# A change to a kernel

A Trainium2 kernel in raw Bass. Each change is traced through the code before it is run; then its result is given, and at the end why.

## The inputs

From the reference program:

~~~python
D_MODEL = 1024
BATCH = 1
SEQ = 256
DEPTH = 2
GRID_W = 64
CTX_LEN = 256
N_MIXERS = 2
HEAD_DIM = 64
DA_HEADS = D_MODEL // (2 * HEAD_DIM)
NA_HEADS = D_MODEL // HEAD_DIM
NA_WIN_ROWS = 8
NA_WIN_COLS = 16
D_FF = ((8 * D_MODEL + 3 * 256 - 1) // (3 * 256)) * 256
ROPE_THETA = 10000.0
Q_BLOCK = 128
EPS = 1e-6
DEPTH_2 = 1
D_CONV = D_MODEL
CONV_WIDTH = 3
MLA_HEADS = 8
QK_NOPE = 128
QK_ROPE = 64
V_HEAD = 128
Q_LORA = 256
KV_LORA = 128
MEM_LEN = 256
MEM_HEADS = 4
MEM_HEAD_DIM = D_MODEL // MEM_HEADS
N_EXPERTS = 16
EXPERT_FF = 1024
CAPACITY_FACTOR = 2
IN_COLS = 3 * D_CONV + Q_LORA + KV_LORA + QK_ROPE + 2 * D_MODEL
_drawn_inputs = setup_inputs
def setup_inputs(seed=0):
    out = dict(first_inputs(seed))
    for name, value in second_inputs(seed + 1).items():
        if name != "x":
            out[name + "_2"] = value
    return out
def setup_inputs(seed=0):
    import zlib
    import numpy as np
    out = dict(_drawn_inputs(seed))
    spreads = {}
    factors = {'norm_mix': 2.88,
     'da_lambda_q1': 4.303,
     'da_lambda_k1': 8.0,
     'da_subln': 3.575,
     'na_rpb': 8.0,
     'norm_mix_g_2': 2.962,
     'conv_b_2': 5.307,
     'q_norm_g_2': 8.0,
     'kv_norm_g_2': 8.0,
     'b_gate_2': 5.979,
     'norm_mem_g_2': 8.0,
     'norm_memkv_g_2': 8.0,
     'norm_moe_g_2': 3.894,
     'norm_final_g_2': 2.828}
    for name, (base, spread) in spreads.items():
        noise = np.random.default_rng([zlib.crc32(name.encode()), seed]).standard_normal(out[name].shape)
        drawn = base * np.exp(spread * noise) if base else spread * noise
        out[name] = __import__('jax').numpy.asarray(drawn.astype(out[name].dtype))
    for name, factor in factors.items():
        out[name] = (out[name] * factor).astype(out[name].dtype)
    return out
~~~

## The kernel

This version passes the check below. Parts that the changes do not touch are left out, as marked.

~~~python
from contextlib import ExitStack
import itertools
import numpy as np
import concourse.bass as bass
from concourse import mybir
F32 = mybir.dt.float32
I32 = mybir.dt.int32
U32 = mybir.dt.uint32
ALU = mybir.AluOpType
ACT = mybir.ActivationFunctionType
AX = mybir.AxisListType
P = 128
D = 1024
KC = D // P
# ... lines 15 to 28 left out
NE = 16
CAP = 2 * LAT // NE
SLOTS = 8
EXPERT_SLOTS = 6
AHEAD = 1
BEHIND = 4
UNIT = KC * P
# ... lines 36 to 40 left out
FOURFOLD = 4 * UNIT
WIDE = FC // 2 * P
PLAIN, PLAIN_IN = 6, 2
# ... lines 44 to 82 left out
def plan():
    stages = [
        Stage("memk", ("memkv", 0), 8, 8, "D"),
# ... lines 86 to 89 left out
        Stage("wo0", ("wo0", 0), 4, 4, "D"), Stage("wo0h", ("wo0", 4), 4, 8, "D", halves=4),
        Stage("gu0", ("gu0", 0), 2 * FC, 2 * FC, "AD", plain=1),
        Stage("down0", ("down0", 0), 12, 6, "D", WIDE, paired=True),
        Stage("down0h", ("down0", 12), 4, 4, "D", WIDE, halves=2), Stage("v1", ("wqkv1", 16), 8, 8, "A", share=(4, 4), closes=(5, 7)),
        Stage("q1", ("wqkv1", 0), 8, 8, "A"), Stage("k1", ("wqkv1", 8), 8, 8, "AD"),
        Stage("wo1", ("wo1", 0), 8, 8, "D", skip=2),
        Stage("gu1p", ("gu1", 0), PLAIN, PLAIN, "D"), Stage("gu1", ("gu1", PLAIN), 2 * FC - PLAIN, 2 * FC - PLAIN, "AD", skip=2),
        Stage("down1", ("down1", 0), 16, 8, "D", WIDE, paired=True, skip=0),
        Stage("winq", ("win", 24), 3, 3, "D"), Stage("winp", ("win", 0), PLAIN_IN, PLAIN_IN, "D"),
        Stage("win", ("win", PLAIN_IN), 24 - PLAIN_IN, 24 - PLAIN_IN, "AD", skip=1),
        Stage("winr", ("win", 43), 1, 1, "D"), Stage("wing", ("win", 27), 16, 4, "D"),
        Stage("uq", ("uq", 0), 3, 12, "A", share=(4, 1)), Stage("uk", ("ukv", 0), 1, 8, "A", share=(8, 1)),
        Stage("uv", ("ukv", 1), 1, 4, "A", share=(4, 1)),
        Stage("pad", ("win", 43), 1, 0, "D"),
        Stage("conv", ("conv_out", 0), 8, 2, "D"), Stage("mla", ("mla_out", 0), 8, 2, "D"),
        Stage("mix", ("mix_out", 0), 8, 8, "D"),
        Stage("memq", ("memq", 0), 8, 8, "D"), Stage("memo", ("memo", 0), 8, 8, "D"),
        Stage("experts", None, 0, 0, "D"),
# ... lines 108 to 110 left out
    for s in stages:
        s.u0, s.c0, s.a0, s.d0, s.k0 = unit, chunk, a, d, k
# ... lines 113 to 121 left out
        a += {"A": s.chunks, "D": 0, "AD": s.chunks // 2}[s.owner]
        d += {"D": s.chunks, "A": 0, "AD": s.chunks // 2}[s.owner]
# ... lines 124 to 130 left out
        self.eng, self.sem, self.n = eng, sem, 0
# ... lines 132 to 135 left out
def diffusion_moe_kernel(nc, t, out):
    st = plan()
    ctx = ExitStack()
    with ctx:
        def sb(name, shape, dt=F32):
            return ctx.enter_context(nc.sbuf_tensor(name, shape, dt))
        def sem(name):
            return ctx.enter_context(nc.semaphore(name))
# ... lines 144 to 185 left out
        def mod_sums(group, part):
            at = aux[:, 6144:8192] if part else big[:, 7168:9216] if group == 3 else\
                (work if group else aux)[:, 2048:4096]
            return at.rearrange("p (c n) -> p c n", c=2)
# ... lines 190 to 194 left out
        down_sums = {n: [(k0, v.rearrange("p (k t) -> p k t", k=nk)) for k0, (v, nk) in
                         zip(itertools.accumulate([0] + [nk for _, nk in parts]), parts)] for n, parts in lists.items()}
# ... lines 197 to 285 left out
        expert_ring = [aux[:, 3072:7168]] + [ring_all[:, j * FOURFOLD:(j + 1) * FOURFOLD] for j in range(3)]\
            + [xn[:, :, :].rearrange("p k t -> p (k t)"), halves[:, :, :, :].rearrange("p a k t -> p (a k t)")]
        assert len(expert_ring) == EXPERT_SLOTS
        experts = {n: t[n].rearrange("(u a) p d -> u (a p d)", a=4).rearrange("u (p x) -> u p x", p=P)
                   for n in ("gate", "up", "down")}
# ... lines 291 to 304 left out
        grow = aux[:, 7168:8192]
# ... lines 306 to 326 left out
        s_eland = [sem(f"expert_unit_landed_{i}") for i in range(EXPERT_SLOTS)]
        s_efirst = [sem(f"first_expert_unit_landed_{i}") for i in range(EXPERT_SLOTS)]
        s_gate0 = sem("first_gate_unit_landed")
        s_gate1 = sem("second_gate_unit_landed")
        s_used = sem("unit_used")
# ... lines 332 to 334 left out
        s_grow = sem("final_weight_loaded")
# ... lines 336 to 405 left out
        s_tokd = sem("token_diagonals")
        s_tokr = sem("token_row_in_psum")
        s_psel = sem("choices_of_next_pair")
        s_gath = sem("tokens_of_next_pair")
        s_pair = sem("choice_of_pair")
        s_hturn = sem("expert_hidden_turned")
        s_hT = sem("expert_hidden_turned_in_sbuf")
        s_ye = sem("expert_out_in_sbuf")
        s_scat = sem("expert_out_scattered")
        s_ssq = sem("output_squares")
# ... lines 416 to 421 stand in the diff
        s_lscat = sem("blocks_of_last_pair_scattered")
        s_outr = sem("output_rstd")
        s_wout = sem("weighted_output_rows")
        s_out = sem("output_stored")
        c_dve = sem("vector_steps")
        norms = [
            ("nmem", memT, memG, KC, LAT, "memkv", 0, None),
            ("n0", hT, xn[:, :, :], KC, TOK, "mix0", 0, 0),
            ("suba", xn[:, 0:4, :], xn[:, 0:4, :], 4, TOK, "subln", 2, None),
            ("subb", xn[:, 4:8, :], xn[:, 4:8, :], 4, TOK, "subln", 2, None),
# ... lines 432 to 443 left out
        for n, (name, src, dst, nk, T, g, inv, m) in enumerate(norms):
# ... lines 445 to 450 left out
        MODS = [(0, 0), (0, 3), (1, 0), (1, 3)]
# ... lines 452 to 520 left out
        def later_done(s, m):
            if s.name in ("gu0", "gu1"):
                return s_late, m if s.name == "gu0" else FC + m
            return s_freeD, s.d0 + (m + 1) * (2 if s.owner == "D" else 1)
# ... lines 525 to 537 left out
        def _(sp):
            sp.dma_start(cols[:, :], t["cols"]).then_inc(s_mem, 16)
            sp.dma_start(memT, t["memT"]).then_inc(s_mem, 16)
            def stream(src, u0, off, n, width):
                full = n // SLOTS if n > 3 * SLOTS and u0 >= SLOTS else 0
                def load(i, j):
                    s = (u0 + j) % SLOTS
                    if u0 + j >= SLOTS or not isinstance(i, int):
                        sp.wait_ge(s_used, i * SLOTS + (u0 + j - SLOTS + 1))
# ... lines 547 to 553 left out
            def early_units(a, b):
                for j in range(a, b):
                    sp.dma_start(early[j], experts["down"][2 * (j % 2) + j // 2]).then_inc(s_early, 16)
            for s in st.values():
                if s.name == "memo":
                    sp.wait_ge(s_used, st["mix"].u0 + 8)
# ... lines 560 to 572 left out
            def second_gate_block(b):
                a = DOUBLE + 512 * b
                sp.dma_start(second_gate[b], experts["gate"][0][:, a:a + 512]).then_inc(s_gate1, 16)
            for b in range(3):
                second_gate_block(b)
            u0 = st["experts"].u0
            def half_of_first(n, h):
                part, j = divmod(n + AHEAD, 4)
                j = (0, 2, 3, 1)[j] if part == 0 else j
                cut = slice(DOUBLE * h, DOUBLE * h + DOUBLE)
                sp.dma_start(expert_ring[n][:, cut], experts[("gate", "up")[part]][2 * (j % 2) + j // 2][:, cut])\
# ... lines 584 to 587 left out
            for need, j in ring_needs:
                sp.wait_ge(s_used, need)
                half_of_first(1 + j // 2, j % 2)
            sp.wait_ge(s_part, NORM["nmoe"]["n"] + 1)
            sp.dma_start(first_gate, experts["gate"][0][:, 0:DOUBLE]).then_inc(s_gate0, 16)
# ... lines 593 to 599 left out
            def last_units(i, base, pair):
                rows = "p (a d) -> p a d"
                for h in range(2):
                    cut = slice(DOUBLE * h, DOUBLE * h + DOUBLE)
                    for e in range(2):
                        n = base + 8 + e
                        if h == 0:
                            sp.wait_ge(s_used, i * 12 + (u0 + n - EXPERT_SLOTS + 1))
                        sp.dma_start(expert_ring[n % EXPERT_SLOTS][:, cut],
                                     experts["down"][i * 4 + 4 * pair + 2 * e][:, cut])\
                          .then_inc(s_second if h else s_eland[n % EXPERT_SLOTS], 16)
                for e in range(2):
                    n = base + 10 + e
                    sp.wait_ge(s_used, i * 12 + (u0 + n - EXPERT_SLOTS + 1))
                    sp.dma_start(expert_ring[n % EXPERT_SLOTS][:, 0:DOUBLE],
                                 experts["down"][i * 4 + 4 * pair + 2 * e + 1][:, 0:DOUBLE]).then_inc(s_third, 16)
                for h in range(2):
                    for e in range(2):
                        n = base + 10 + e
                        half = slice(512 * h, 512 * h + 512)
                        sp.dma_start(expert_ring[n % EXPERT_SLOTS].rearrange(rows, a=4)[:, 2:4, half],
                                     experts["down"][i * 4 + 4 * pair + 2 * e + 1].rearrange(rows, a=4)[:, 2:4, half])\
                          .then_inc(s_llast if h else s_eland[n % EXPERT_SLOTS], 16)
            def pair_units(i, base, pair, parts, last=False):
# ... lines 624 to 630 stand in the diff
                        sp.dma_start(expert_ring[slot], experts[name][i * 4 + (4 * pair + 2 * (j % 2) + j // 2)])\
                          .then_inc(s_eland[slot], 16)
            pair_units(0, -AHEAD, 0, ("gate", "up"))
            with sp.Fori(0, NE // 2 - 2) as i:
                pair_units(i, 8 - AHEAD, 1, ("gate", "up", "down"))
            pair_units(NE // 2 - 2, 8 - AHEAD, 1, ("gate", "up", "down"), last=True)
            last_units(NE // 2 - 2, 8 - AHEAD, 1)
            for h in range(2):
                for q in range(2):
                    sp.wait_ge((s_resA, s_res)[q], h + 1)
# ... lines 641 to 644 left out
        def _(pool):
            pool.dma_start(lamv[:, :, :].rearrange("p a b -> p (a b)"),
                           bass.AP(t["lam"].tensor, 0, [[0, P], [1, 4 * HD]])).then_inc(s_lamin, 16)
# ... lines 648 to 650 left out
            for n in range(MOD_UNITS):
                (l, g), part, k = MOD_GROUPS[n // 16], n // 8 % 2, n % 8
# ... lines 653 to 656 left out
                pool.dma_start(mod_unit(n), t[f"ada{l}"][16 * g + 2 * k + part]).then_inc(s_mland[n % 3], 16)
            pool.wait_ge(s_mred, len(MOD_GROUPS))
            pool.wait_ge(s_used, st["down0h"].u0)
            table = HEADS * RPB_R * RPB_C
            pool.dma_start(rpb_copies, bass.AP(t["rpb"].tensor, 0, [[0, GRID_W], [1, table]])).then_inc(s_copies, 16)
            pool.wait_ge(s_copies, 16)
            for r in range(4):
                for rr in range(4):
                    o = 64 * (r % 2)
                    pool.dma_start(
                        bias[o:o + 64, r // 2, :, rr * GRID_W:(rr + 1) * GRID_W],
                        bass.AP(rpb_copies.tensor, (rr - r + 7) * RPB_C + 15,
                                [[table - 1, GRID_W], [RPB_R * RPB_C, HEADS], [1, GRID_W]])).then_inc(s_bias, 16)
            bias0 = COL["b_gate"][0]
            pool.dma_start(gate_row, bass.AP(t["cols"].tensor, bias0, [[1, 16], [NCOLS, P], [1, 1]]),
                           allow_slow_non_contiguous=True).then_inc(s_gcopy, 16)
            pool.wait_ge(s_gcopy, 16)
            pool.wait_ge(s_wide, st["down1"].chunks // 2)
            pool.dma_start(gate_bias, bass.AP(gate_row.tensor, 0, [[0, P], [1, 16 * P]])).then_inc(s_brow, 16)
            pool.wait_ge(s_ropeD, 8)
# ... lines 677 to 684 stand in the diff
                pe.wait_ge(s_land[(u0 + j) % SLOTS], i * (16 * per // SLOTS) + 16 * ((u0 + j) // SLOTS + 1))
            def slot(u0, j):
                return (u0 + j) % SLOTS
            def banks_read(s):
                if s.a0:
                    pe.wait_ge(s_freeA, s.a0)
                if s.d0:
                    pe.wait_ge(s_freeD, s.d0)
            def bank_free(s, i, c, per=0):
                if isinstance(i, int):
# ... lines 695 to 697 left out
                elif s.owner == "AD":
                    base, sm = (s.a0, s_freeA) if c % 2 == 0 else (s.d0, s_freeD)
                    pe.wait_ge(sm, i * (per // 2) + (base + c // 2 - 2 + 1))
# ... lines 701 to 706 left out
            def computed(s, c, mm):
                if s.raises(c)[0] == "used":
                    mm.then_inc(s_used, s.share[1])
                else:
                    mm.then_inc(s_chunk, 1)
            def rows(s, rhs, T, nk=KC, per_chunk=1, ready=None, between=None, straight=False):
# ... lines 713 to 716 left out
                def unit(i, j):
                    c, part = j // per_chunk, j % per_chunk
                    landed(s.u0, i, j)
                    if part == 0:
                        bank_free(s, i, c, SLOTS // per_chunk)
                    for k in range(kper):
                        kk = part * kper + k
                        if ready and j < per_chunk:
                            pe.wait_ge(ready[0], ready[1] + kk)
                        mm = pe.matmul(ps[:, bank(s, c), 0:T], ring[:, slot(s.u0, j), k * P:(k + 1) * P], rhs(kk),
                                       start=kk == 0, stop=kk == nk - 1)
                    mm.then_inc(s_used, 1)
# ... lines 729 to 738 left out
            def seven(s, ready=None, between=None, lead=True):
# ... lines 740 to 745 left out
                def parts(m):
                    b = pair_bank(s, m)
                    gate, up = ring[:, slot(s.u0, 2 * m), 0:UNIT], ring[:, slot(s.u0, 2 * m + 1), 0:UNIT]
                    return gate, up, ps[:, b, 0:LAT], ps[:, b + 1, 0:LAT], ps[:, b + 1, LAT:TOK], ps[:, b + 2, 0:LAT], \
                        ps[:, b + 2, LAT:TOK]
                def first(m):
                    gate, up, p1, p6, p7, p4, p5 = parts(m)
# ... lines 753 to 759 left out
                    for k in range(4):
                        if m == 0 and ready:
                            pe.wait_ge(ready[0], ready[1] + k)
                        mm = pe.matmul(p1, gate[:, k * P:(k + 1) * P], xn[:, k, 0:CTX], start=k == 0, stop=False,
                                       skip_group_check=True)
                    mm.then_inc(s_p1, 1)
                def second(m):
                    gate, up, p1, p6, p7, p4, p5 = parts(m)
                    pe.wait_ge(s_p1sb, order(s, m) + 1)
                    for k in range(4, KC):
                        if m == 0 and ready:
                            pe.wait_ge(ready[0], ready[1] + k)
                        mm = pe.matmul(p1, gate[:, k * P:(k + 1) * P], xn[:, k, 0:CTX], start=False, stop=k == KC - 1,
                                       skip_group_check=True)
                    mm.then_inc(s_p2, 1)
                def others(m):
                    gate, up, p1, p6, p7, p4, p5 = parts(m)
# ... lines 777 to 786 left out
                    product(m, p7, up[:, 0:512], lambda k: T3[:, k, :]).then_inc(s_pq, 1)
                    if m >= 2 + s.plain:
                        pe.wait_ge(*later_done(s, m - 2))
                    product(m, p4, up[:, 512:UNIT], lambda k: T4[:, k, :])
# ... lines 791 to 794 left out
                def last(m):
                    gate, up, p1, p6, p7, p4, p5 = parts(m)
# ... lines 797 to 801 left out
                    mm.then_inc(s_used, 2)
                def plain(at, unit, tokens, ready=None, middle=None):
                    landed(s.u0, 0, unit)
                    for k in range(KC):
# ... lines 806 to 809 left out
                        mm = pe.matmul(ps[:, at, tokens], ring[:, slot(s.u0, unit), k * P:(k + 1) * P],
                                       xn[:, k, tokens], start=k == 0, stop=k == KC - 1)
                    return mm
                if s.plain:
# ... lines 814 to 821 left out
                    plain(1, 1, late).then_inc(s_used, 2)
# ... lines 823 to 836 left out
            def seven_narrow(s, tokens, ready, clear, between=None):
# ... lines 838 to 845 left out
                def parts(m):
                    b = pair_bank(s, m)
                    gate, up = ring[:, slot(s.u0, 2 * m), 0:UNIT], ring[:, slot(s.u0, 2 * m + 1), 0:UNIT]
                    return gate, up, ps[:, b, 0:P], ps[:, b + 1, 0:P], ps[:, b + 1, P:LAT], ps[:, b + 2, 0:P], \
                        ps[:, b + 2, P:LAT]
                def first(m):
                    gate, up, p1, p6, p7, p4, p5 = parts(m)
# ... lines 853 to 857 left out
                    for k in range(4):
                        if m == 0:
                            pe.wait_ge(ready[0], ready[1] + k)
                        mm = pe.matmul(p1, gate[:, k * P:(k + 1) * P], tokens[:, k, early], start=k == 0, stop=False,
                                       skip_group_check=True)
                    mm.then_inc(s_p1, 1)
                def second(m):
                    gate, up, p1, p6, p7, p4, p5 = parts(m)
                    pe.wait_ge(s_p1sb, order(s, m) + 1)
                    for k in range(4, KC):
                        if m == 0:
                            pe.wait_ge(ready[0], ready[1] + k)
                        mm = pe.matmul(p1, gate[:, k * P:(k + 1) * P], tokens[:, k, early], start=False,
                                       stop=k == KC - 1, skip_group_check=True)
                    mm.then_inc(s_p2, 1)
                def others(m):
                    gate, up, p1, p6, p7, p4, p5 = parts(m)
# ... lines 875 to 883 left out
                    product(p7, up[:, 0:512], lambda k: T3[:, k // 2, k % 2, :]).then_inc(s_pq, 1)
                    if m >= 2:
                        pe.wait_ge(*later_done(s, m - 2))
                    product(p4, up[:, 512:UNIT], lambda k: T4[:, k // 2, k % 2, :])
                    product(p5, S1, lambda k: T1[:, k // 2, k % 2, :], first=False, last=False).then_inc(s_pq, 1)
                def last(m):
                    gate, up, p1, p6, p7, p4, p5 = parts(m)
                    S4 = weight_sums[s.name][m % 2][2]
                    pe.wait_ge(s_up, order(s, m) + 1)
                    product(p5, S4, lambda k: tokens[:, 4 + k, later], first=False).then_inc(s_used, 2)
# ... lines 894 to 906 left out
            def seven_down(s, between):
# ... lines 908 to 915 left out
                def unit(m, j):
                    return lambda k: ring[:, slot(s.u0, 4 * m + j), k * P:(k + 1) * P]
# ... lines 918 to 938 left out
                def others(m):
# ... lines 940 to 947 left out
                    product(ps[:, b + 2, LAT:TOK], sums("S4"), tokens_of(1, late), first=False).then_inc(s_used, 4)
# ... lines 949 to 965 left out
            def narrow_down(s, before):
# ... lines 967 to 976 left out
                def unit(m, j):
                    return lambda k: ring[:, slot(s.u0, 4 * m + j), k * P:(k + 1) * P]
# ... lines 979 to 993 left out
                def others(m):
# ... lines 995 to 1001 left out
                    product(ps[:, b + 1, 0:P], sums(S2), sums(T2)).then_inc(s_used, 1)
# ... lines 1003 to 1008 left out
                    product(ps[:, b + 2, 0:P], unit(m, 3), sums(T4)).then_inc(s_used, 3)
# ... lines 1010 to 1052 left out
            def tokens(s, lhs, order, after=None, inside=None):
                seen = -1
                for c, (g, q) in enumerate(order):
# ... lines 1056 to 1059 left out
                    s0 = slot(s.u0, 4 * g)
# ... lines 1061 to 1069 left out
            def norm_sums(name):
                N = NORM[name]
# ... lines 1072 to 1083 left out
            def norm_stat(name, src=stats):
                N = NORM[name]
# ... lines 1086 to 1091 left out
                else:
                    g = 32 * min(N["nk"], 4)
                    b, at = stat_at(name)
                    for q in range(at, at + nt):
                        mm = pe.matmul(ps[:, b, q:q + 1], src[0:g, (q - at) * P:(q - at + 1) * P], thirty[0:g, :], start=True,
# ... lines 1097 to 1109 left out
            def first_heads(s):
                def part(c, ks):
                    for k in ks:
# ... lines 1113 to 1115 left out
                        mm = pe.matmul(ps[:, bank(s, c), :], ring[:, slot(s.u0, c), k * P:(k + 1) * P], xn[:, k, :],
# ... lines 1117 to 1122 left out
                for c in range(4):
                    landed(s.u0, 0, c)
                    bank_free(s, 0, c)
                    part(c, range(4))
# ... lines 1127 to 1131 left out
                for c in range(4):
                    part(c, range(4, KC)).then_inc(s_used, 1)
            def halved(s, rhs, nk, between):
                n = s.halves
                parts = s.units // n
                for j in range(2 * n):
                    c = j % n
                    bank_free(s, 0, j)
                    for part in range(parts):
                        landed(s.u0, 0, c * parts + part)
                        for k in range(nk // parts):
                            kk = part * (nk // parts) + k
                            mm = pe.matmul(ps[:, bank(s, j), 0:LAT], ring[:, slot(s.u0, c * parts + part), k * P:(k + 1) * P],
                                           rhs(kk, j // n), start=kk == 0, stop=kk == nk - 1)
                        if j >= n:
                            mm.then_inc(s_used, 1)
                        elif part == parts - 1:
                            mm.then_inc(s_chunk, 1)
                        if (j, part) in between:
                            between[j, part]()
            def attention(name):
                a, b, _, _ = JOBS[name]
                def scores(j):
# ... lines 1155 to 1157 left out
                    for p in range(2):
                        for n, (l, r, o, w) in enumerate(J["scores"][p]):
# ... lines 1160 to 1162 left out
                def turn(j):
                    J, bf = jobs[j], j % 3
                    pe.wait_ge(s_prob, j + 1)
                    for g, blocks in enumerate(J["groups"]):
# ... lines 1167 to 1169 left out
                        for n, (p, k) in enumerate(blocks):
# ... lines 1171 to 1173 left out
                def values(j):
# ... lines 1175 to 1177 left out
                    for g, mms in enumerate(J["pv"]):
# ... lines 1179 to 1203 left out
            def rotate(c, pair, rot):
                if c >= 2:
                    pe.wait_ge(s_ropeD, c - 1 if c < 8 else 8)
                for n, a in enumerate(pair):
# ... lines 1208 to 1267 left out
            def groups_of_columns(first, last, between=None):
                def parts(G):
# ... lines 1270 to 1278 left out
                def start_block(G):
                    low, high, x, p1, p6, p7, p4, p5 = parts(G)
# ... lines 1281 to 1289 left out
                def end_block(G):
                    low, high, x, p1, p6, p7, p4, p5 = parts(G)
# ... lines 1292 to 1296 left out
                def sums(G):
                    low, high, x, p1, p6, p7, p4, p5 = parts(G)
# ... lines 1299 to 1317 left out
                def last_product_of(G):
                    low, high, x, p1, p6, p7, p4, p5 = parts(G)
                    S4 = group_weight_sums[G % 2][2]
                    pe.wait_ge(s_gup, G + 1)
                    for k in range(4):
                        mm = pe.matmul(p5, x(4 + k, 1), S4[:, k], start=False, stop=k == 3, skip_group_check=True)
                        if k == 0:
                            mm.then_inc(s_used, 2)
                        elif k == 2:
                            mm.then_inc(s_used, 2)
# ... lines 1328 to 1361 left out
            for name, mper, nk, rhs in small_rows:
                s = st[name]
                for c in range(s.chunks):
# ... lines 1365 to 1368 left out
                    for k in range(nk):
                        n = (c % mper) * nk + k
                        mm = pe.matmul(ps[:, bank(s, c), 0:LAT], ring[:, slot(s.u0, j), n * P:(n + 1) * P], rhs(k),
                                       start=k == 0, stop=k == nk - 1)
                    computed(s, c, mm)
            for c, pair in enumerate(([mq[:, 8, :], mq[:, 9, :]], [mq[:, 10, :], mq[:, 11, :]], [u[:, 43, :]])):
# ... lines 1375 to 1377 left out
            for c in range(4):
                bank_free(s, 0, c)
                computed(s, c, pe.matmul(ps[:, bank(s, c), 0:512], u[:, 26, (c // 2) * P:(c // 2 + 1) * P],
                                         ring[:, slot(s.u0, 0), (c % 2) * 512:(c % 2 + 1) * 512], start=True,
# ... lines 1382 to 1385 left out
            pe.transpose(ps[:, 6, 0:P], ident, ident).then_inc(s_used, 1)
# ... lines 1387 to 1420 left out
            N = NORM["nmoe"]
# ... lines 1422 to 1475 left out
            u0 = st["experts"].u0
# ... lines 1477 to 1484 left out
            def product(i, base, part, lhs, ahead=False, order=None):
                first, order = order == FIRST_GATE, order or (0, 1)
                for kk in order:
                    srcs = []
                    for e in range(2):
                        n = 3 * e - 1 if first and kk == 0 else e if first else base + 4 * part + 2 * kk + e
                        if ahead:
                            srcs.append(blocks(early[2 * kk + e]))
                        elif n < 0:
                            pe.wait_ge(s_gate0, 16)
                            pe.wait_ge(s_gate1, 64)
                            srcs.append(blocks(first_gate) + second_gate)
                        elif n < EXPERT_SLOTS and base < 0:
# ... lines 1498 to 1505 stand in the diff
                        for e in range(2):
                            for h in range(2):
                                o = 64 * e + 32 * h
                                mm = pe.matmul(ps[o:o + 32, (4, 5, 7)[part], :], lhs(k, e),
                                               srcs[e][2 * a + h], start=kk == order[0] and a == 0,
                                               stop=kk == order[-1] and a == 3)
                            if a == 3 and not ahead and not (first and kk == e == 0):
                                mm.then_inc(s_used, 1)
                return mm
            def gathered_tokens(k, e):
                return xe[:, k, e * CAP:(e + 1) * CAP]
            def pair_steps(i, pair, base, last=False, gated=False):
                if not gated:
                    pe.wait_ge(s_xe, i + (pair + 1))
                    product(i, base, 0, gathered_tokens, order=FIRST_GATE if pair == 0 else None)
# ... lines 1521 to 1523 left out
                product(i, base, 1, gathered_tokens)
# ... lines 1525 to 1532 left out
                if pair == 0:
                    pe.wait_ge(s_xe, 2)
                    product(0, base + PER_PAIR - PER_PART, 0, gathered_tokens)
# ... lines 1536 to 1538 left out
                mm = product(i, base, 2, hidden, ahead=pair == 0)
# ... lines 1540 to 1547 left out
                mm.then_inc(s_scat, 1)
            pair_steps(0, 0, -AHEAD)
            pair_steps(0, 1, 8 - AHEAD, gated=True)
            with pe.Fori(0, NE // 2 - 3) as i:
                pair_steps(i, 2, 20 - AHEAD)
            pair_steps(NE // 2 - 2, 1, 8 - AHEAD, last=True)
            def last_product(kk, h):
                for a in range(2):
                    for e in range(2):
                        o, n, r = 64 * e + 32 * a, 16 - AHEAD + kk // 2 * 2 + e, kk % 2 * 2 + a
                        mm = pe.matmul(ps[o:o + 32, (7, 5)[h], :], hidden(2 * kk + a, e),
                                       expert_ring[n % EXPERT_SLOTS][:, r * UNIT + h * 512:r * UNIT + (h + 1) * 512],
                                       start=kk == 0, stop=kk == 3)
                return mm
            def last_scatter(h, q):
                pe.matmul(ps[:, 2 * q + h, :], gx[:, 0, q * P:(q + 1) * P], (ye, ye_last)[h], start=False, stop=False,
                          skip_group_check=True).then_inc(s_lscat, 1)
            for kk in range(4):
                if kk in (1, 2):
                    constants()
                if kk in (1, 2):
# ... lines 1569 to 1576 stand in the diff
            mm.then_inc(s_lprod, 1)
            pe.wait_ge(s_ye, NE // 2)
            pe.wait_ge(s_gx, NE // 2 + 1)
            last_scatter(0, 0)
            pe.wait_ge(s_llast, 32)
            last_product(3, 1).then_inc(s_lprod, 1)
            last_scatter(0, 1)
            pe.wait_ge(s_ye, NE // 2 + 1)
            last_scatter(1, 0)
            last_scatter(1, 1)
        def chunk_ready(eng, s, i, c, per=0):
            which, n = s.raises(c)
            eng.wait_ge(s_used if which == "used" else s_chunk, i * (per * s.units // s.chunks) + n)
# ... lines 1590 to 1602 left out
        def _(act):
            def squares(name, only=None):
                N = NORM[name]
# ... lines 1606 to 1622 left out
            def group_sums(name, dst=stats):
                N = NORM[name]
# ... lines 1625 to 1634 left out
            def shift(name, ks=range(KC)):
                N = NORM[name]
                l, part = MODS[N["m"]]
                for k in ks:
                    act.wait_ge(s_nD, N["n0"] + k + 1)
                    if N["T"] == TOK:
                        act.activation(xn[:, k, 0:CTX], xn[:, k, 0:CTX], ACT.Identity,
                                       bias=mod[:, l, 8 * part + k, 0:1])
                        act.activation(xn[:, k, lat], xn[:, k, lat], ACT.Identity,
                                       bias=mod[:, l, 8 * part + k, 1:2]).then_inc(s_nA, 1)
                    else:
                        dst, c = N["dst"][:, k, :], N["cond"]
                        act.activation(dst, dst, ACT.Identity, bias=mod[:, l, 8 * part + k, c:c + 1]).then_inc(s_nA, 1)
# ... lines 1648 to 1673 left out
            def pair_silus(s, beside):
                first_half(s, 1)
                shift("n1l")
                act.wait_ge(s_used, s.u0 + 2)
# ... lines 1678 to 1690 left out
            def silu_moved(s, m):
# ... lines 1692 to 1694 left out
                gate = moved[m % 2]
                act.activation(silu_out[:, m % 2, 0:LAT], gate[:, 0:LAT], ACT.Silu,
                               bias=gate[:, LAT:LAT + 1]).then_inc(s_silu, 1)
# ... lines 1698 to 1731 left out
            def turned(j):
                J = jobs[j]
                for g, blocks in enumerate(J["groups"]):
# ... lines 1735 to 1904 left out
            for q in (1, 0):
                act.wait_ge(s_moe, 2 if q else 4)
                for j, b in enumerate(turned_banks[q]):
# ... lines 1908 to 1915 left out
            u0 = st["experts"].u0
            def pair_steps(i, pair, base, last=False):
                act.wait_ge(s_used, i * 12 + (base + 4))
# ... lines 1919 to 1925 left out
                else:
                    act.wait_ge(s_used, i * 12 + (base + 12))
                act.activation(ye, ps[:, 7, :], ACT.Copy).then_inc(s_ye, 1)
            pair_steps(0, 0, u0 - AHEAD)
            with act.Fori(0, NE // 2 - 2) as i:
                pair_steps(i, 1, u0 + 8 - AHEAD)
            pair_steps(NE // 2 - 2, 1, u0 + 8 - AHEAD, last=True)
# ... lines 1933 to 1950 left out
        def _(dve):
# ... lines 1952 to 1961 left out
            def weighted(name, k):
                N = NORM[name]
# ... lines 1964 to 1974 left out
            def rstd(name, n, r=rs):
                dve.wait_ge(s_stat, NORM[name]["n"] + 1)
                v = var[:, 0:n]
                b, at = stat_at(name)
# ... lines 1979 to 1985 left out
                else:
                    link(dve.tensor_scalar(v, ps[:, b, at:at + n], EPS, None, ALU.add))
# ... lines 1988 to 2005 left out
            def scale(name, bc, ks=None):
                N = NORM[name]
                for k in ks or range(N["nk"]):
# ... lines 2009 to 2011 left out
                    elif N["T"] == TOK:
                        for c, sl in enumerate((slice(0, CTX), lat)):
# ... lines 2014 to 2060 left out
            def gains(m, g):
                l, part = MODS[m]
                dve.wait_ge(s_mod, MOD_GROUPS.index((l, (part + 1) // 2)) + 1)
                dve.scalar_tensor_tensor(gain[:, m, :, :], mod[:, l, 8 * (part + 1):8 * (part + 2), :], 1.0,
                                         col(g, 0, 8).unsqueeze(2).to_broadcast([P, 8, 2]), ALU.add,
                                         ALU.mult).then_inc(s_gain, 1)
            def gated_half(s, j, l, part):
                chunk_ready(dve, s, 0, j)
                c, later = KC - s.halves + j % s.halves, j // s.halves
                dve.scalar_tensor_tensor(halves[:, later, c, :], ps[:, (s.c0 + j) % 4, 0:LAT],
                                         mod[:, l, 8 * part + c, later:later + 1], halves[:, later, c, :], ALU.mult,
                                         ALU.add).then_inc(s_freeD, 1)
            def gated_add(s, l, part, T, then=None):
                for c in range(s.chunks):
                    chunk_ready(dve, s, 0, c)
                    b = (s.c0 + c) % 4
                    if T == TOK:
                        dve.scalar_tensor_tensor(hT[:, c, 0, :], ps[:, b, 0:CTX], mod[:, l, 8 * part + c, 0:1],
                                                 hT[:, c, 0, :], ALU.mult, ALU.add)
                    dve.scalar_tensor_tensor(h2[:, c, :], ps[:, b, T - LAT:T], mod[:, l, 8 * part + c, 1:2],
# ... lines 2081 to 2088 left out
            def sum_tokens(s, shifted):
# ... lines 2090 to 2096 left out
                if s.plain:
                    dve.wait_ge(s_used, s.u0 + 2)
                dve.tensor_tensor(T3, b22, b12, ALU.subtract).then_inc(s_tsum, 1)
            def sum_weights(s, m, beside=None):
# ... lines 2101 to 2105 left out
                gate, up = units
                if m >= 2:
                    dve.wait_ge(s_used, s.u0 + 2 * (m - 1))
                link(dve.tensor_tensor(S1, up[:, 0:512], up[:, 512:UNIT], ALU.add))
                link(dve.tensor_tensor(S2, S1, gate[:, 0:512], ALU.subtract))
                if beside:
                    beside()
                dve.tensor_tensor(up[:, 0:512], gate[:, 0:512], up[:, 0:512], ALU.subtract)
                dve.tensor_tensor(S4, gate[:, 512:UNIT], S2, ALU.subtract).then_inc(s_wsum, 1)
            def pair_halves(s, m, scale=None):
                b, half = pair_bank(s, m), second_sum[:, m % 2, :]
                def plus(dst, p, other):
                    if scale is None:
                        return dve.tensor_tensor(dst, p, other, ALU.add)
                    return dve.scalar_tensor_tensor(dst, p, scale, other, ALU.mult, ALU.add)
# ... lines 2121 to 2128 left out
            def pair_sums(s, c0, n, mods):
                for m in range(s.chunks // 2):
                    scale = pair_scale(s, m)
                    plus, p, half = pair_halves(s, m, scale if scale < 1 else None)
                    up = qk[:, c0 + 2 * m + 1, :].rearrange("p (a t) -> p a t", a=2)
                    plus(up, p.rearrange("p (a t) -> p a t", a=2),
# ... lines 2135 to 2137 left out
                    dve.wait_ge(s_used, s.u0 + 2 * (m + 1))
# ... lines 2139 to 2141 left out
            def pair_products(s, beside):
# ... lines 2143 to 2145 left out
                for m in range(1, FC):
                    mods = 0 if m in (4, 13) else 1
                    plus, p, half = pair_halves(s, m)
                    up = hid[:, m, :].rearrange("p (a t) -> p a t", a=2)
                    plus(up, p.rearrange("p (a t) -> p a t", a=2),
# ... lines 2151 to 2155 left out
                    dve.wait_ge(s_used, s.u0 + 2 * (m + 1))
# ... lines 2157 to 2162 left out
            def down_products(s):
# ... lines 2164 to 2166 left out
                def weights(m):
# ... lines 2168 to 2172 left out
                    def parts(name, left, right, op):
# ... lines 2174 to 2177 left out
                    link(parts("S1", lambda k: a21[:, k], lambda k: a22[:, k], ALU.add))
                    S1 = down_sums["S1"][0][1]
                    link(parts("S2", lambda k: S1[:, k], lambda k: a11[:, k], ALU.subtract))
# ... lines 2181 to 2189 left out
                dve.wait_ge(s_used, s.u0)
# ... lines 2191 to 2197 left out
                for m in range(3):
# ... lines 2199 to 2214 left out
                    dve.wait_ge(s_used, s.u0 + 4 * (m + 1))
# ... lines 2216 to 2294 left out
            def moved_product(s, m):
                up = moved[2 + m % 2]
                dve.wait_ge(s_silu, m + 1)
                dve.wait_ge(s_freeD, s.d0 + 2 * m + 2)
                dve.scalar_tensor_tensor(hid[:, m, 0:LAT], up[:, 0:LAT], up[:, LAT:LAT + 1], silu_out[:, m % 2, 0:LAT],
# ... lines 2300 to 2310 left out
            def narrow_halves(s, m, up, later=None, beside=None):
# ... lines 2312 to 2317 left out
                dve.tensor_tensor(up.rearrange("p (a t) -> p a t", a=2),
# ... lines 2319 to 2322 left out
                dve.wait_ge(s_used, s.u0 + 2 * (m + 1))
                dve.tensor_tensor(half if later is None else later, ps[:, b + 2, P:LAT], half,
                                  ALU.add).then_inc(s_late if later is None else s_freeD, 1)
            def narrow_products(s):
                for m in range(s.chunks // 2):
                    at = hid[:, PLAIN // 2 + m, 0:LAT]
                    narrow_halves(s, m, at)
                    def product():
                        dve.wait_ge(s_gsilu, FC + m)
                        dve.wait_ge(s_up, order(s, m) + 1)
                        dve.tensor_tensor(at, at, silu_out[:, m % 2, 0:LAT], ALU.mult).then_inc(s_freeD, 1)
# ... lines 2334 to 2339 left out
            def rope(first, xs, cos, sin):
                for c, x in enumerate(xs, first):
# ... lines 2342 to 2482 left out
            l, part = MODS[3]
            dve.tensor_copy(x3[:, :, LAT:LAT + 1], mod[:, l, 8 * part:8 * part + 8, 1:2])
# ... lines 2485 to 2529 left out
            def sums_of_group(G, parts=(0, 1, 2, 3)):
                name, g = groups[G]
                S1, S2, S4 = group_weight_sums[G % 2]
                if 0 in parts:
# ... lines 2534 to 2540 left out
                if 0 in parts:
                    link(dve.tensor_tensor(S1, high, high2, ALU.add))
                if 1 in parts:
                    link(dve.tensor_tensor(S2, S1, low, ALU.subtract))
                if 2 in parts:
                    dve.tensor_tensor(high, low, high, ALU.subtract)
                if 3 in parts:
                    dve.tensor_tensor(S4, low2, S2, ALU.subtract).then_inc(s_gw, 1)
            def group_rows(G, following=False):
# ... lines 2550 to 2552 left out
                def place(q, at, src):
                    if name == "wing":
                        return dve.tensor_tensor(gate_rows[:, q, at], src, gate_bias[:, at], ALU.add)
                    if name == "conv":
                        return dve.tensor_tensor(conv_rows[:, q, at], src, gate_rows[:, q, at], ALU.mult)
                    gate = gate_rows[:, q, D + at.start:D + at.stop]
# ... lines 2559 to 2707 left out
            def pair_steps(i, pair, base, last=False):
                dve.wait_ge(s_sg, i + (pair + 1))
                dve.wait_ge(s_used, i * 12 + (base + 8))
# ... lines 2711 to 2716 left out
                dve.tensor_copy(pair_choice.unsqueeze(1), choice[:, bass.ds(i + pair, 1), :]).then_inc(s_pair, 1)
# ... lines 2718 to 2722 left out
                if not last:
                    dve.wait_ge(s_gath, i + (pair + 1))
                    dve.tensor_copy(xe, ps[:, 6, :].rearrange("p (k n) -> p k n", k=KC)).then_inc(s_xe, 1)
                    dve.wait_ge(s_scat, i + (pair + 1))
# ... lines 2727 to 2732 left out
            dve.wait_ge(s_grow, 16)
            def weighted_out(h, q):
                dve.wait_ge(s_ssq, 2 * h + q + 1)
                cut = slice(512 * h, 512 * h + 512)
                dve.tensor_tensor(otok[:, q, cut], ps[:, 2 * q + h, :], grow[:, cut], ALU.mult).then_inc(s_wout, 1)
# ... lines 2738 to 2852 left out
~~~

## The check

Each version is built for the chip and then run in the instruction-level simulator with its race detector on. The run must end, and the outputs must be finite and agree with the reference within bounds. A version can fail by a data race, a semaphore race, a deadlock, NaN or inf, wrong values, a read of memory that it has not written, or a refusal by the build. The simulator fills memory that was never written with NaN and refuses most reads of bytes that still belong to an earlier tile.

## Change 1, to the kernel above

~~~diff
--- before.py
+++ after.py
@@ -416,6 +416,7 @@
         s_res = sem("later_output_rows")
         s_resA = sem("first_output_rows")
         s_second = sem("second_rows_of_last_units_landed")
+        s_odd = [sem(f"second_queue_unit_landed_{i}") for i in range(EXPERT_SLOTS)]
         s_third = sem("third_rows_of_last_units_landed")
         s_llast = sem("second_halves_of_last_units_landed")
         s_lprod = sem("halves_of_last_product")
@@ -624,7 +625,7 @@
                 for part, name in enumerate(parts):
                     for j in range(4):
                         n = 4 * part + j
-                        if base + n < EXPERT_SLOTS and base < 0 or last and n >= 8:
+                        if base + n < EXPERT_SLOTS and base < 0 or last and n >= 8 or base > 0 and n % 2:
                             continue
                         slot = (base + n) % EXPERT_SLOTS
                         sp.wait_ge(s_used, i * 12 + (u0 + base + n - EXPERT_SLOTS + 1))
@@ -677,8 +678,21 @@
             pool.dma_start(cst[:, CONST["cos"][0]:CONST["sin"][1]], t["rope2"]).then_inc(s_tab, 16)
             pool.wait_ge(s_osb, JOBS["mem"][3])
             pool.dma_start(own, t["own"]).then_inc(s_tab, 16)
-            pool.wait_ge(s_scat, 1)
-            pool.dma_start(grow, bass.AP(t["final2"].tensor, 0, [[0, P], [1, D]])).then_inc(s_grow, 16)
+            u0, base = st["experts"].u0, 8 - AHEAD
+            def odd_units(i, parts):
+                for part, name in enumerate(parts):
+                    for j in (1, 3):
+                        n = base + 4 * part + j
+                        slot = n % EXPERT_SLOTS
+                        pool.wait_ge(s_used, i * 12 + (u0 + n - EXPERT_SLOTS + 1))
+                        pool.dma_start(expert_ring[slot], experts[name][i * 4 + (6 + j // 2)])\
+                            .then_inc(s_odd[slot], 16)
+            for i in range(NE // 2 - 2):
+                odd_units(i, ("gate", "up", "down"))
+                if i == 1:
+                    pool.wait_ge(s_scat, 1)
+                    pool.dma_start(grow, bass.AP(t["final2"].tensor, 0, [[0, P], [1, D]])).then_inc(s_grow, 16)
+            odd_units(NE // 2 - 2, ("gate", "up"))
         @block.tensor
         def _(pe):
             def landed(u0, i, j, per=SLOTS):
@@ -1498,8 +1512,10 @@
                             pe.wait_ge(s_efirst[n], 32)
                             srcs.append(blocks(expert_ring[n]))
                         else:
-                            pe.wait_ge(s_eland[n % EXPERT_SLOTS], i * (12 // EXPERT_SLOTS * 16)
-                                       + 16 * (n // EXPERT_SLOTS))
+                            at = n % EXPERT_SLOTS
+                            other = base > 0 and at % 2 == 0
+                            pe.wait_ge((s_odd if other else s_eland)[at], i * (12 // EXPERT_SLOTS * 16)
+                                       + 16 * (n // EXPERT_SLOTS - (other and at == 0)))
                             srcs.append(blocks(expert_ring[n % EXPERT_SLOTS]))
                     for a in range(4):
                         k = 4 * kk + a
@@ -1569,8 +1585,9 @@
                     pe.wait_ge((s_second, s_third)[kk - 1], 32)
                 for e in range(2 if kk in (0, 3) else 0):
                     n = 16 - AHEAD + kk // 2 * 2 + e
-                    pe.wait_ge(s_eland[n % EXPERT_SLOTS], (NE // 2 - 2) * (12 // EXPERT_SLOTS * 16)
-                               + 16 * (n // EXPERT_SLOTS))
+                    at = n % EXPERT_SLOTS
+                    pe.wait_ge(s_eland[at], 16 * (1 + (at == 0)) if at % 2 == 0 else
+                               (NE // 2 - 2) * (12 // EXPERT_SLOTS * 16) + 16 * (n // EXPERT_SLOTS))
                 mm = last_product(kk, 0)
                 if kk < 3:
                     last_product(kk, 1)
~~~

### Trace

1. Hunks in order.
 - Hunk 1 adds six semaphores, `s_odd[0..5]`.
 - Hunk 2 makes SP's `pair_units` skip odd n when `base > 0`.
 - Hunk 3 gives those units to the Pool queue (`odd_units`) and moves the `grow` load behind trip 1. It touches `expert_ring`, `s_used`, `s_odd`, `s_scat`, `s_grow`.
 - Hunk 4 makes PE's `product` wait on `s_odd` for even ring slots when `base > 0`.
 - Hunk 5 rewrites the `s_eland` counts before `last_product`.

2. Do both queues together load every unit once, into the right slot? With base = 7, SP keeps n = 0, 2, 4, 6, 8, 10, so units 7, 9, 11, 13, 15, 17 go to slots 1, 3, 5, 1, 3, 5. Pool takes `n = base + 4 * part + j` with j in (1, 3), so units 8, 10, 12, 14, 16, 18 go to slots 2, 4, 0, 2, 4, 0. The split is disjoint and complete, and each slot gets two loads a trip. Pair 0 has base = -1, so `base > 0 and n % 2` is false there. Its only ring load is n = 7, unit 6, slot 0 on `s_eland[0]`, still from SP. `and` binds tighter than `or`, so the older two skip terms keep their meaning.

3. Is the source the same? SP had `i * 4 + (4 * pair + 2 * (j % 2) + j // 2)` with pair 1. For j = 1 that is 6, for j = 3 it is 7. Pool has `6 + j // 2`, giving 6 and 7. The largest index is 6·4 + 7 = 31, and 16 experts at two such units each give 32, so it stays in range. The operands are the same DRAM and SBUF views, with no cast and no transpose. The Trainium skill's DMA page lets GpSimd issue a plain copy, so the new issuer is legal.

4. Can Pool overwrite a slot before it is consumed? Pool waits `s_used >= i * 12 + (u0 + n - 5)`. Trip 0, unit 8, slot 2: the count is u0 + 3. In `product` PE raises `s_used` once for each ring unit, except `first and kk == e == 0`, which belongs to the separate first gate unit (-1). The value of `FIRST_GATE` is left out, but its four units contribute three increments for units 0, 1 and 2 in any order, so u0 + 3 covers unit 2. Unit 12, slot 0: the count is u0 + 7, reached after unit 6. Trip 3, unit 14: 36 + u0 + 9, after that trip's unit 8. Trip 6, unit 14: 72 + u0 + 9. Each replaced unit is past its last matmul, and PE waited for its landing before that matmul, so write after read and write after write are both ordered across the two queues.

5. Are the PE waits on `s_odd` met by exactly the right load? The term is `i * 32 + 16 * (n // 6 - (other and at == 0))`. Call with base = 7, i = 0:
 - unit 8: 16; unit 10: 16; unit 12: 16·(2 − 1) = 16;
 - unit 14: 32; unit 16: 32; unit 18: 16·(3 − 1) = 32.
 These are the first and second loads on slots 2, 4, 0. The loop runs i = 0..4 with base 19. Unit 20 in slot 2 needs 48, the third load; unit 24 in slot 0 needs 16·(4 − 1) = 48, also the third. Middle trip i = 2, unit 20: 64 + 48 = 112, the seventh load, which is Pool trip 3's first. All match.

6. The early gate call is `product(0, base + PER_PAIR - PER_PART, 0, ...)` inside pair 0. Do its constants make the base 7? Their definitions are left out, but pair 1 is then entered `gated` at base 7, and twelve units a pair less four a part give −1 + 8 = 7. So units 7..10 use `s_eland[1]`, `s_odd[2]`, `s_eland[3]`, `s_odd[4]`. Part 1 of pair 0 has base −1 and reaches unit 6, where `other` is false: `s_eland[0] >= 16`, met by SP. This closes.

7. Last pair, i = 6, base 7. Before it each `s_odd` of slots 0, 2, 4 stands at 12·16 = 192. Pool's last call loads gate and up only: units 8, 10, 12, 14. Unit 8 needs 208, unit 10 needs 208, unit 12 needs 208, unit 14 needs 224. The loads bring slot 2 to 224 and slots 4 and 0 to 208. No further `s_odd` wait follows, because the last down product takes the hunk 5 path.

8. Hunk 5. `last_units` still loads units 15..18 from SP, raising `s_eland` for slots 3, 4, 5, 0. `s_eland[4]` had no earlier increment: pair 0 skips unit 4, and every later slot 4 unit raises `s_odd`. It becomes 16, and the wait is `16 * (1 + False)` = 16. `s_eland[0]` had one from unit 6 and becomes 32; the wait is 32. For slots 3 and 5 the wait is 192 + 32 = 224: SP made 12 loads in the loop, one more at n = 2 or n = 4, then the last one, 14·16 = 224. The other halves keep `s_second`, `s_third` and `s_llast`, which did not change.

9. Can two loads in flight share one semaphore? The DMA page warns that a later transfer's partial increments can satisfy a wait for an earlier one. Slot 2's next load waits for `s_used` past the previous unit, whose matmul followed PE's full wait. So one load at most is outstanding for each `s_odd[slot]`. For slots 0 and 4 the SP load in `last_units` waits for 72 + u0 + 13 and 72 + u0 + 11, after units 12 and 10, and it raises a different semaphore from Pool's.

10. Can in-order Pool block? Before trip 0 it waits on `s_osb` and loads `own`, neither depending on expert results. Trip 0 then waits only on earlier expert units, which SP supplies. At `i == 1` it waits `s_scat >= 1`. Its preceding units needed `s_used` up to 12 + u0 + 13, unit 24 of pair 2's down product. Pair 0's scatter is earlier in PE's program, so PE cannot wait for a later Pool load before it. SP in turn waits only on `s_used` in unit order, so no cycle appears.

11. `grow`, `aux[:, 7168:8192]`, is loaded later but still behind `s_scat >= 1`, and it does not overlap slot 0's `aux[:, 3072:7168]`. Its printed reader is behind `dve.wait_ge(s_grow, 16)`. After trip 1 Pool's remaining waits are on `s_used`, and none depends on `s_grow`. ACT and DVE wait on `s_used`, whose increments did not change.

12. Resources. Six semaphores are added; the full list is partly left out, so the total cannot be formed. Two of the waits take `i` as a loop value in the same form as before, and a bool subtracted from an int stays an int. Pool's trips are unrolled, so its counts are constants. SWDGE can be held back by VectorE's port lock, which delays descriptors but does not drop them.

13. Weighing. No fault was found. The riskiest new access is Pool's write of unit 12 into slot 0, last filled by SP; `pool.wait_ge(s_used, i * 12 + (u0 + n - EXPERT_SLOTS + 1))` closes it, with the slot 0 correction in PE's count. The remaining doubt is the unseen semaphore total. The forecast is a pass.

Verdict before the run: it passes the check (chance of passing: 88 in 100).

### Result

The version passed the check. It also gave the right result on a Trainium2 chip.

## Why change 1 passed

A near version deadlocked:

~~~text
DeadlockException: Deadlock detected!
simulate(): machine quiescent with 41 timeline(s) still parked — deadlock:
  core 0 I-1000: parked on SemWait { wait: SyncWait { sync_type: semaphore, id: 215, ant_name: Some("expert_out_scattered"), wait_mode: sem_ge_imm, wait_value: Some(1), wait_reg: None }, receive_overhead_ns: 8 }
  core 0 I-12574: parked on SemWait { wait: SyncWait { sync_type: semaphore, id: 215, ant_name: Some("expert_out_scattered"), wait_mode: sem_ge_imm, wait_value: Some(1), wait_reg: None }, receive_overhead_ns: 11 }
[cut]
~~~

From that version to this one (the hunks that bear on the fault; 3 others are left out):

~~~diff
--- before.py
+++ after.py
@@ -678,6 +679,4 @@
             pool.wait_ge(s_osb, JOBS["mem"][3])
             pool.dma_start(own, t["own"]).then_inc(s_tab, 16)
-            pool.wait_ge(s_scat, 1)
-            pool.dma_start(grow, bass.AP(t["final2"].tensor, 0, [[0, P], [1, D]])).then_inc(s_grow, 16)
             u0, base = st["experts"].u0, 8 - AHEAD
             def odd_units(i, parts):
@@ -688,7 +687,10 @@
                         pool.wait_ge(s_used, i * 12 + (u0 + n - EXPERT_SLOTS + 1))
                         pool.dma_start(expert_ring[slot], experts[name][i * 4 + (6 + j // 2)])\
-                            .then_inc(s_eland[slot], 16)
+                            .then_inc(s_odd[slot], 16)
             for i in range(NE // 2 - 2):
                 odd_units(i, ("gate", "up", "down"))
+                if i == 1:
+                    pool.wait_ge(s_scat, 1)
+                    pool.dma_start(grow, bass.AP(t["final2"].tensor, 0, [[0, P], [1, D]])).then_inc(s_grow, 16)
             odd_units(NE // 2 - 2, ("gate", "up"))
         @block.tensor
~~~

The easiest place to break was Pool's wait on `s_scat`. Pool's waits block the loads printed after them, and PE now needs Pool's loads before it can scatter. In pair 0 PE runs `product(0, base + PER_PAIR - PER_PART, 0, gathered_tokens)`, pair 1's gate units 7 to 10, before `mm.then_inc(s_scat, 1)`. Units 8 and 10 come only from Pool.

The near version had `pool.wait_ge(s_scat, 1)` ahead of `odd_units`. Pool waited for pair 0's scatter, while PE waited for unit 8 before issuing it: a cycle. Its message shows two instructions parked on `expert_out_scattered` at 1. I-1000 is likely Pool's wait and I-12574 likely DVE's `dve.wait_ge(s_scat, i + (pair + 1))` of pair 0.

The passing version puts the wait under `if i == 1:`, after trips 0 and 1. By then Pool has issued units 8 and 10. Trip 1's last load also waits for `s_used` at u0 + 25, which includes unit 24 of pair 2, and PE reaches that after pair 0's scatter. So the wait is met. The rule comes from the code's program order and the message. The separate `s_odd` counts also match their loads; what the shared `s_eland` would do with the wait moved is not run.

The trace in hindsight. The forecast was right. Step 10 decided it, with step 6 naming units 8 and 10 as Pool's; step 13 instead ranked the slot 0 overwrite as riskiest.

False in step 10: "earlier expert units, which SP supplies"; trip 0's unit 14 waits for u0 + 9, which includes unit 8, Pool's own. Also there: "unit 24 of pair 2's down product"; with base 19 the parts are 19 to 22, 23 to 26 and 27 to 30, so unit 24 belongs to the up product. False in step 12: "Two of the waits take `i` as a loop value"; one does, in `product`.

Step 6 inferred base 7 from left-out constants, and step 12 left the semaphore total open. The pass settles the total; the deadlock supports the early gate call's need for Pool's unit.

To carry over. When loads move to another engine's in-order queue, check every wait already on that queue: the event it awaits must not need a load placed behind it, including loads that a consumer takes early for the next pair.
